# A change to a kernel

A Trainium2 kernel in raw Bass. Each change is traced through the code before it is run; then its result is given, and at the end why.

## The inputs

From the reference program:

~~~python
D_MODEL = 1024
BATCH = 1
SEQ = 256
DEPTH = 1
HEAD_DIM = 64
N_HEADS_A = 8
N_KV_A = 2
GQA_GROUP = N_HEADS_A // N_KV_A
N_HEADS_B = 8
WIDTH_A = N_HEADS_A * HEAD_DIM
WIDTH_B = N_HEADS_B * HEAD_DIM
KV_WIDTH_A = N_KV_A * HEAD_DIM
IN_WIDTH = WIDTH_A + 2 * KV_WIDTH_A + 3 * WIDTH_B
D_FF = 2816
CONV_WIDTH = 3
GRID_W = 64
ROPE_THETA = 10000.0
ROPE_AXIS_DIM = HEAD_DIM // 2
Q_BLOCK = 128
DIL_BLOCK = 64
DILATED_PATTERNS = ((128, 1), (512, 4), (2048, 16))
NORM_EPS = 1e-6
NEG_INF = -1e30
DEPTH_2 = 2
CTX_LEN = 256
ATT_HEADS = 8
ATT_HEAD_DIM = 64
ATT_QK_DIM = ATT_HEADS * 2 * ATT_HEAD_DIM
ATT_V_DIM = ATT_HEADS * 2 * ATT_HEAD_DIM
ROPE_BASE = 10000.0
ROPE_PAIRS = ATT_HEAD_DIM // 4
SSD_D_INNER = 2 * D_MODEL
SSD_HEAD_DIM = 64
SSD_HEADS = SSD_D_INNER // SSD_HEAD_DIM
SSD_GROUPS = 8
SSD_STATE = 128
SSD_CONV = 5
SSD_CHUNK = 128
SSD_CONV_DIM = SSD_D_INNER + 2 * SSD_GROUPS * SSD_STATE
D_FF_2 = 4 * D_MODEL
N_BRANCH = 2
N_MOD = 6
_drawn_inputs = setup_inputs
def setup_inputs(seed=0):
    out = dict(first_inputs(seed))
    for name, value in second_inputs(seed + 1).items():
        if name != "x":
            out[name + "_2"] = value
    return out
def setup_inputs(seed=0):
    import zlib
    import numpy as np
    out = dict(_drawn_inputs(seed))
    spreads = {}
    factors = {'conv_b': 4.52,
     'norm_mix_g_2': 4.553,
     'conv_b_2': 8.0,
     'ssd_d_2': 8.0,
     'ssd_norm_g_2': 7.683,
     'lambda_q1_2': 4.79,
     'lambda_k1_2': 8.0,
     'lambda_q2_2': 8.0,
     'lambda_k2_2': 8.0,
     'attn_subln_g_2': 8.0}
    for name, (base, spread) in spreads.items():
        noise = np.random.default_rng([zlib.crc32(name.encode()), seed]).standard_normal(out[name].shape)
        drawn = base * np.exp(spread * noise) if base else spread * noise
        out[name] = __import__('jax').numpy.asarray(drawn.astype(out[name].dtype))
    for name, factor in factors.items():
        out[name] = (out[name] * factor).astype(out[name].dtype)
    return out
~~~

## The kernel

This version passes the check below. Parts that the changes do not touch are left out, as marked.

~~~python
from contextlib import ExitStack, contextmanager
import numpy as np
import concourse.bass as bass
from concourse import mybir
F32 = mybir.dt.float32
F32R = mybir.dt.float32r
ALU = mybir.AluOpType
ACT = mybir.ActivationFunctionType
AX = mybir.AxisListType
P = 128
SEQ = 256
T = 2 * SEQ
# ... lines 13 to 34 left out
def shape_constants():
# ... lines 36 to 48 left out
    col = np.tile(np.arange(64, dtype=np.float32), 4)
# ... lines 50 to 52 left out
    for p in range(P):
        d = p % HD
        ang1[p] = (row if d < 32 else col) * inv[d % 16]
        e = p % 32
        ang2[p] = (row if e < 16 else col) * inv[e % 16]
# ... lines 58 to 76 left out
    def made(self, sem, k=1):
        self.skip(sem, k)
        return sem, k
    def need(self, sem, k=1):
        self.skip(sem, k)
        return sem, self.value(sem)
# ... lines 83 to 96 left out
def two_blocks(nc, a, const, out):
    with ExitStack() as ctx:
# ... lines 99 to 106 left out
        with ExitStack() as plain:
# ... lines 108 to 116 left out
            big2 = work("big2", 8192)
# ... lines 118 to 121 left out
        def view(buf, at, *dims):
            n = int(np.prod(dims))
            flat = buf[:, at:at + n]
            if len(dims) == 1:
                return flat
            if len(dims) == 2:
                return flat.rearrange("p (a b) -> p a b", a=dims[0])
            return flat.rearrange("p (a b c) -> p a b c", a=dims[0], b=dims[1])
# ... lines 130 to 161 left out
        vstage = view(big2, 7 * T * 2, n_stage, P)
        V = sb("V", [P, n_rows])
        def col(name, j=0):
            return V[:, rows[name] + j:rows[name] + j + 1]
# ... lines 166 to 175 left out
        mod = sb("mod", [P, N_MOD, 2])
        mod_in = sb("mod_in", [P, N_MOD, 2])
        ctanh_b = sb("ctanh_b", [P, T])
        amix = sb("amix", [P, KT, 2])
        amlp = sb("amlp", [P, KT, 2])
        hgate = sb("hgate", [P, KT, 2])
        eps = sb("eps", [P, 1])
        spare = sb("spare", [P, 1])
        stat = sb("stat", [P, 256])
        by_head = sb("by_head", [P, TT, 7 * SSD_HEADS])
        dt, dta, wst = (by_head[:, :, n * 64:(n + 1) * 64] for n in range(3))
        of_group = sb("of_group", [P, TT, 7, GH])
        edec = sb("edec", [P, TT, 192])
        rms = ctanh_b[:, :]
        xin = view(mid_o, 0, TT, D)
        x_squares = view(mid_a, D, LT, D)
        x_diag = view(mid_a, 0, LT, P)
        x_sums, x_rms, x_rstd, x_gain = (stat[:, n:n + k] for n, k in ((196, LT), (198, LT), (200, LT), (212, KT)))
        V_TURNS = -(-n_stage // 4)
        X_TURNS = KT // 2
        SETUP_TURNS = X_TURNS + 1 + X_TURNS + V_TURNS
        const_loaded, tables_loaded, ctx_loaded, gain_loaded, vec_loaded, small_loaded = map(
            sem, ("const_loaded", "tables_loaded", "ctx_loaded", "gain_loaded", "vec_loaded", "small_loaded"))
        x_loaded = [sem(f"x_loaded{t}") for t in range(LT)]
        slot_loaded = [sem(f"slot_loaded{s}") for s in range(SLOTS)]
        mod_ready = sem("mod_ready")
        mod_copied = sem("mod_copied")
        mod_read = sem("mod_read")
        tile_ready = sem("tile_ready")
        act_freed = sem("act_freed")
        dve_freed = sem("dve_freed")
        turned = sem("turned")
        turned_freed = sem("turned_freed")
        fence = sem("fence")
        act_step = sem("act_step")
        dve_step = sem("dve_step")
        pool_step = sem("pool_step")
        squares, mean_sq, rms_ready, scaled = map(sem, ("squares", "mean_sq", "rms_ready", "scaled"))
        sq_summed, rms_diag, rms_spread = map(sem, ("sq_summed", "rms_diag", "rms_spread"))
        vec_ready, lam_sum, lam_exp, cond_tanh, cond_ready, mods_ready = map(
            sem, ("vec_ready", "lam_sum", "lam_exp", "cond_tanh", "cond_ready", "mods_ready"))
        head_sq, head_ms, head_rms, head_normed, rot_ready, rot_done = map(
            sem, ("head_sq", "head_ms", "head_rms", "head_normed", "rot_ready", "rot_done"))
        s_ready, max_ready, p_ready, a_ready, t_ready, at_ready, o_ready, o_done = map(
            sem, ("s_ready", "max_ready", "p_ready", "a_ready", "t_ready", "at_ready", "o_ready", "o_done"))
        y_squared, y_summed, tok_rms, tok_scaled = map(sem, ("y_squared", "y_summed", "tok_rms", "tok_scaled"))
        conv_mid, taps_done, gate_act = map(sem, ("conv_mid", "taps_done", "gate_act"))
        dt_abs, dt_exp, dt_one, dt_ln, dta_ready, dec_ready, dec_exp = map(
            sem, ("dt_abs", "dt_exp", "dt_one", "dt_ln", "dta_ready", "dec_ready", "dec_exp"))
        conv_tanh, chan_ready, z_tanh = map(sem, ("conv_tanh", "chan_ready", "z_tanh"))
        dta_rounded, dta_split = map(sem, ("dta_rounded", "dta_split"))
        tok_turned, tok_ready, cb_ready, cb_masked, seg_in, seg_ready, e_ready, dtu_ready, m_ready = map(
            sem, ("tok_turned", "tok_ready", "cb_ready", "cb_masked", "seg_in", "seg_ready", "e_ready",
                  "dtu_ready", "m_ready"))
        xw_ready, xd_ready, st_ready, hin_ready, y_ready, y_done = map(
            sem, ("xw_ready", "xd_ready", "st_ready", "hin_ready", "y_ready", "y_done"))
        split_ready = sem("split_ready")
        round_ready = sem("round_ready")
        hi_ready = sem("hi_ready")
        lo_ready = sem("lo_ready")
        put_aside = sem("put_aside")
        half_aside = [sem(f"half_aside{n}") for n in range(2)]
        taken_back = sem("taken_back")
        relu_ready, squared = map(sem, ("relu_ready", "squared"))
        gated, out_ready, stored = map(sem, ("gated", "out_ready", "stored"))
        slab_loaded, slab_freed, slab_used, first_slab, up_slabs = [], [], [], {}, []
        def part_of_slab(at, n, kt, width):
            return view(R, at[n % len(at)], kt, width)
        def lo_slab(s, kt, width):
            return view(R, AT["ring"] + s * SLAB, kt, width)
        x_aside, merged_aside = (nc.dram_tensor(name, (P, KT * T), F32, kind="Internal").ap()
                                 for name in ("x_aside", "merged_aside"))
        def aside(buf, cols):
            return buf[:, 0:KT * cols].rearrange("p (k n) -> p k n", k=KT)
        block = ctx.enter_context(nc.Block())
        def tiles(w):
            return w.rearrange("(k p) n -> p k n", p=P)
        w_in, w_out, w_up, w_down = (tiles(a[n]) for n in ("w_in", "w_out", "w_up", "w_down"))
        def of_layer(name, l):
            return tiles(a[name][l])
# ... lines 256 to 262 stand in the diff
        mix1 = view(mid_a, 0, KT, SEQ)
        cv1 = view(big2, 0, 2, 2, SEQ)
        qT = [view(big1, 0, KT, T), view(big1, 0, KT, SEQ)]
        kT = view(big1, KT * T, KT, T)
        v2 = view(mid_v, 0, TT, D)
        rot2 = edec[:, :, :].rearrange("p t n -> p (t n)")[:, 0:2 * SEQ].rearrange("p (a b) -> p a b", a=2)
        mod_rows = rot2
        o2 = view(mid_o, 0, TT, D)
        prob = view(big2, 0, 2, 2 * T)
        amat = view(big2, 4 * T, 2, T)
        amatT = view(big2, 6 * T, 2, T)
        atmp = view(big2, 8 * T, 2, T)
        yg = view(big2, 0, TT, SSD_IN)
        junk = view(mid_v, 0, SSD_IN)
        squares_out = lam_in[:, 0, :, :].rearrange("p a b -> p (a b)")
        merged = [view(mid_a, 0, KT, T), view(mid_a, 0, KT, SEQ)]
        gs = xT
        x_back = [view(big2, KT * T, KT, T), view(big2, KT * T, KT, SEQ)]
        y_diag = view(K, 9 * P, TT, P)
        def slabs_at(*names):
            return [AT[name] + n * SLAB for name in names for n in range(2)]
        mix_at = [slabs_at("big2"), [AT["mid_a"] + SLAB, AT["big1"] + SLAB] + slabs_at("big2")]
        first_q = [slabs_at("mid_v"), [AT["mid_a"] + SLAB, AT["mid_a"]]]
        gate_at = [slabs_at("big2"), [AT["big1"] + 2 * SLAB, AT["big1"] + 3 * SLAB] + slabs_at("big2")]
        mlp_at = [slabs_at("mid_o"), slabs_at("mid_a") + [AT["mid_o"] + SLAB, AT["mid_o"]]]
        first_mlp = [[AT["big1"] + 2 * SLAB, AT["big1"] + 3 * SLAB], mlp_at[1][0:2]]
        out_sq = [view(big1, 0, KT, T), view(mid_v, SLAB, KT, SEQ)]
        h_hi, h_lo = view(R, AT["mid_o"], KT, T), view(R, AT["big2"] + KT * T, KT, T)
        def by_layer(name, tiles_n, at=0):
            return [view(R, AT[name] + at, tiles_n, T), view(R, AT[name] + at, tiles_n, SEQ)]
        att_hi, att_lo = by_layer("big1", KT), by_layer("big1", KT, KT * T)
        y_hi = by_layer("big1", YT)
        def y_lo(l, f):
            cols = T if l == 0 else SEQ
            return view(R, (AT["mid_v"] if f < KT else AT["mid_a"]) + f % KT * cols, cols)
        hs_hi, hs_lo = view(R, AT["mid_o"], KT, T), view(R, AT["hT"], KT, T)
        def half_hi(s):
            return AT["ring"] + s * SLAB + SLAB // 2
        def group_hi(s, q):
            return half_hi(s) if q < 2 else AT["xT"] + (q - 2) * SLAB
        back = [view(mid_o, 0, KT, T), view(mid_o, 0, KT, SEQ)]
        merged_hi, merged_lo = by_layer("hT", KT), by_layer("mid_o", KT)
        hm_hi = [view(R, AT["mid_v"], KT, T), view(R, AT["mid_v"], KT, SEQ)]
        hm_lo = view(R, AT["hT"], KT, T)
        ffn_hi, ffn_lo = view(R, AT["big1"], FFT, SEQ), view(R, AT["big2"] + 8 * SEQ, FFT, SEQ)
        up_at = slabs_at("mid_o") + [AT["mid_a"]]
        up_rest_at = [AT["mid_a"] + SLAB, AT["mid_v"] + SLAB, AT["big1"] + 3 * SLAB]
        down_at = slabs_at("mid_a", "mid_o")
        hid_hi, hid_lo = ([view(R, AT[big], YT, T), view(R, AT[big], HIDT, SEQ)] for big in ("big1", "big2"))
        chans = [[view(mid_a, 4 * T * (n ^ l), 4, T) for n in range(2)] for l in range(LAYERS)]
        at = 9 * P
        ctanh = [K[:, at:at + T], ctanh_b[:, :]]
        sz = [view(big1, 7168, TT, GW), view(K, at + 4 * SEQ, TT, GW)]
        xtok = view(big1, 0, TT, GW)
        btok = view(big1, 1024, TT, P)
        cb_lo = view(big1, 1536, TT, P)
        cb_up = view(big1, 2048, TT, P)
        seg_parts = [[view(R, AT["big1"] + 2560 + (2 * d + n) * GH * P, GH * P) for n in range(2)] for d in range(2)]
        dta_hi = view(R, AT["big1"] + 2560, TT, 64)
        dta_parts = [view(mid_v, 3328, TT, 64), view(big1, 5632, TT, 64)]
        tri = [view(R, AT["big1"] + 5888 + n * P, P) for n in range(2)]
        ex = view(big1, 4608, 2, GH * P)
        dt_up = view(big1, 6144, 2, GH * P)
        xw = view(mid_v, 0, 6, GW)
        hin = view(mid_v, 1536, 6, GW)
        ys = view(mid_v, 3072, GW)
        xd = view(mid_v, 3584, 2, GW)
        dtx = [view(big2, KT * T + n * 256, TT, 2 * SSD_HEADS) for n in range(6)]
        def y_chunks(l):
            return range(TT) if l == 0 else range(LT)
        F_STATES = [2, 3, 0]
        B_STATES = [3, 2, 1]
        HF = {3: 0, 0: 1, 1: 2}
        HB = {2: 3, 1: 4, 0: 5}
        def units2(l):
            return [(h, q) for h in range(HEADS) for q in range(TT if l == 0 else LT)]
        UNITS1 = [(kind, hp, q) for kind in "AB" for hp in range(4) for q in range(LT)]
        EARLY, LATE = 12, 12
        def spread(units, first, count):
            at = {}
# ... lines 343 to 348 left out
        def _(sp):
# ... lines 350 to 492 left out
            res = view(big2, 0, LT, D)
# ... lines 494 to 500 left out
        def _(pe):
# ... lines 502 to 697 left out
            def head_squares(n):
                pe.wait_ge(*c.need(head_sq, 2))
                if n >= 4:
                    pe.wait_ge(*c.need(head_rms))
                pe.matmul(PS[:, 4 + n % 4, :], heads, sq1[:, 2 * n:2 * n + 2, :], start=True, stop=True)\
# ... lines 703 to 721 left out
            pe.wait_ge(*c.need(head_normed, 6))
            for n in range(3):
                pe.matmul(PS[:, 4 + n, :], turn1, raw1[:, 2 * n:2 * n + 2, :], start=True, stop=True).then_inc(*c.made(rot_ready))
# ... lines 725 to 729 left out
            c.skip(head_rms, 4)
            def scores1(u):
                kind, hp, q = UNITS1[u]
                if u == UNITS1.index(("B", 0, 0)):
                    pe.wait_ge(*c.need(head_normed, 8))
                if u >= 2:
                    pe.wait_ge(*c.need(p_ready))
                for e in range(2):
# ... lines 738 to 740 left out
                    mm = pe.matmul(PS[:, 2 * (u % 2) + e, 0:SEQ], raw1[r, tq, q * P:(q + 1) * P], raw1[r, tk, :],
# ... lines 742 to 1087 left out
        def _(act):
# ... lines 1089 to 1158 left out
            def unload_head(j):
# ... lines 1160 to 1162 left out
                act.activation(sq1[:, j, :], PS[:, b, 0:SEQ], ACT.Square).then_inc(*c.made(head_sq))
                act.activation(raw1[:, j, :], PS[:, b, 0:SEQ], ACT.Copy).then_inc(*c.made(act_freed))
            def head_roots(n):
                act.wait_ge(*c.need(head_ms))
                act.activation(sq1[:, 2 * n:2 * n + 2, :], PS[:, 4 + n % 4, :].rearrange("p (a b) -> p a b", a=2), ACT.Sqrt,
                               scale=1.0 / HD, bias=eps[:, 0:1]).then_inc(*c.made(head_rms))
# ... lines 1169 to 1218 left out
            for f in range(KT):
                turned_to(mix1[:, f, :], SEQ, col("outa_norm_g", f) if f < 4 else col("outb_norm_g", f - 4))
# ... lines 1221 to 1234 left out
            def taps(j):
                for e in range(2):
                    b = (tile0 + 2 * j + e) % 4
                    act.wait_ge(*c.need(tile_ready))
                    act.activation(cv1[:, j % 2, e, :], PS[:, b, 0:SEQ], ACT.Identity, scale=col("conv_w", 44 + 22 * e + j),
                                   bias=col("conv_b", 22 * e + j)).then_inc(*c.made(conv_mid))
# ... lines 1241 to 1254 left out
            for l in range(LAYERS):
# ... lines 1256 to 1346 left out
                for f in range(KT):
                    turned_to(att_hi[l][:, f, :], q_cols, col("attn_subln_g_2", l), hi_ready)
# ... lines 1349 to 1542 left out
                for f in range(YT):
                    turned_to(y_hi[l][:, f, :], q_cols, col("ssd_norm_g_2", l * YT + f), hi_ready)
# ... lines 1545 to 1611 left out
            res = view(big2, 0, LT, D)
# ... lines 1613 to 1621 left out
        def _(dve):
# ... lines 1623 to 1628 left out
            def settle(sem=None):
                dve.wait_ge(*c.sofar(sem or dve_step))
            def step(ins):
                return ins.then_inc(*c.made(dve_step))
# ... lines 1633 to 1636 left out
            def norm(gain, cols, rest=None):
                dve.wait_ge(*c.need(rms_ready))
                rstd = PS[:, 4, :]
                if cols == T:
                    step(dve.reciprocal(stat[:, 208:208 + TT], stat[:, 204:204 + TT]))
# ... lines 1642 to 1646 left out
                else:
                    step(dve.reciprocal(rstd[:, 0:cols], rstd[:, 0:cols]))
# ... lines 1649 to 1709 left out
                step(dve.scalar_tensor_tensor(out=dst[:, :, :], in0=mod[:, m0:m0 + KT, :], scalar=1.0, in1=bc(V[:, g0:g0 + KT], 2),
                                              op0=ALU.add, op1=ALU.mult))
            dve.memset(eps[:, :], EPS).then_inc(*c.made(vec_ready))
            turns = [0]
            def from_turn(dst, n, parts=1):
                b = 4 + turns[0] % 4
                turns[0] += 1
                dve.wait_ge(*c.need(turned))
                src = PS[:, b, 0:n]
                dve.tensor_copy(dst, src.rearrange("p (a b) -> p a b", a=parts) if parts > 1 else src)\
                    .then_inc(*c.made(turned_freed))
            for m in range(X_TURNS):
                from_turn(xT[:, 2 * m:2 * m + 2, 0:SEQ], T, 2)
            from_turn(x_gain, KT)
            settle(turned_freed)
            dve.wait_ge(const_loaded, 16)
            dve.wait_ge(*c.need(rms_ready))
            step(dve.reciprocal(x_rstd, x_rms))
            settle()
            for t in range(LT):
                dve.tensor_scalar(x_diag[:, t, :], ident, x_rstd[:, t:t + 1], None, ALU.mult).then_inc(*c.made(rms_diag))
            dve.wait_ge(*c.need(rms_spread))
            for k in range(KT):
                dve.scalar_tensor_tensor(out=hT[:, k, 0:SEQ], in0=xT[:, k, 0:SEQ], scalar=x_gain[:, k:k + 1],
                                         in1=PS[:, 4, 0:SEQ], op0=ALU.mult, op1=ALU.mult).then_inc(*c.made(scaled))
            dve.wait_ge(small_loaded, 16 * 9 * LAYERS)
            for l in range(LAYERS):
                for n in range(2):
                    pr = view(big1, 14 * SEQ + (2 * l + n) * HD, HD)
                    step(dve.tensor_tensor(pr, lam_in[:, l, 2 * n, :], lam_in[:, l, 2 * n + 1, :], ALU.mult))
                    settle()
                    ins = dve.reduce_sum(lam_s[:, 2 * l + n:2 * l + n + 1], pr, AX.X)
                    if l == LAYERS - 1 and n == 1:
                        ins.then_inc(*c.made(lam_sum))
                    else:
                        step(ins)
            for m in range(X_TURNS):
                from_turn(xT[:, 2 * m:2 * m + 2, SEQ:T], T, 2)
            for b in range(V_TURNS):
                n = min(512, n_rows - 512 * b)
                from_turn(V[:, 512 * b:512 * b + n], n)
            dve.wait_ge(*c.need(lam_exp))
            step(dve.tensor_tensor(lam_s[:, 8:10], lam_s[:, 5:8:2], lam_s[:, 4:8:2], ALU.subtract))
            settle()
            for l in range(LAYERS):
                lam_init = 0.8 - 0.6 * float(np.exp(-0.3 * l))
                step(dve.tensor_scalar(neg_lam[:, l:l + 1], lam_s[:, 8 + l:9 + l], -lam_init, None, ALU.add))
            dve.wait_ge(*c.need(lam_exp))
            step(dve.tensor_scalar(neg_a[:, :, :], neg_a[:, :, :], -1.0, None, ALU.mult))
            dve.wait_ge(*c.need(cond_tanh))
            step(dve.scalar_tensor_tensor(out=craw[:, :, :], in0=ctan[:, :, :], scalar=1.0, in1=craw[:, :, :],
                                          op0=ALU.add, op1=ALU.mult))
            settle()
            step(dve.memset(cact[:, :, :], 0.0))
            settle()
            dve.tensor_scalar(cact[:, :, 0:2], craw[:, :, :], 0.5, None, ALU.mult).then_inc(*c.made(cond_ready))
            n_c2 = LAYERS * 6 * 32
            half_conv = V[:, rows["conv_w_2"]:rows["conv_w_2"] + n_c2]
            step(dve.tensor_scalar(half_conv, half_conv, 0.5, None, ALU.mult))
            q_gain = V[:, rows["qa_norm_g"]:rows["qa_norm_g"] + 2]
            step(dve.tensor_scalar(q_gain, q_gain, HD ** -0.5, None, ALU.mult))
            settle()
            passed(20)
            gains = ["qa_norm_g"] * 4 + ["ka_norm_g"] * 2 + ["qb_norm_g"] * 4 + ["kb_norm_g"] * 4
            def norm_heads(n):
                dve.wait_ge(*c.need(head_rms))
                step(dve.reciprocal(sq1[:, 2 * n:2 * n + 2, :], sq1[:, 2 * n:2 * n + 2, :]))
                settle()
                for j in (2 * n, 2 * n + 1):
                    dve.scalar_tensor_tensor(out=raw1[:, j, :], in0=raw1[:, j, :], scalar=col(gains[j]), in1=sq1[:, j, :],
                                             op0=ALU.mult, op1=ALU.mult).then_inc(*c.made(head_normed))
            for n in range(3):
                norm_heads(n)
            settle(head_normed)
            dve.wait_ge(tables_loaded, 16)
            for n in range(3):
                dve.wait_ge(*c.need(rot_ready))
                t2 = rot1[:, n, :].rearrange("p (a b) -> p a b", a=2)
                src = raw1[:, 2 * n:2 * n + 2, :]
                step(dve.tensor_tensor(t2, PS[:, 4 + n, :].rearrange("p (a b) -> p a b", a=2), bc_mid(sin1, 2), ALU.mult))
# ... lines 1790 to 1797 stand in the diff
                dve.wait_ge(*c.need(s_ready))
                if kind == "A":
                    src = PS[:, 2 * (u % 2):2 * (u % 2) + 2, 0:SEQ]
                else:
                    for e in range(2):
                        slope = 2.0 ** -(2 * hp + e + 1)
                        if u - 2 >= 8 and e == 0:
                            dve.wait_ge(p_ready, u - 1)
                        step(dve.scalar_tensor_tensor(out=atmp[:, u % 2, e * SEQ:(e + 1) * SEQ], in0=far[q], scalar=slope,
                                                      in1=PS[:, 2 * (u % 2) + e, 0:SEQ], op0=ALU.mult, op1=ALU.add))
                    settle()
                    src = atmp[:, u % 2, :].rearrange("p (a b) -> p a b", a=2)
                dve.tensor_reduce(stat[:, 2 * u:2 * u + 2], src, AX.X, ALU.max, negate=True).then_inc(*c.made(max_ready))
            def weights1(u):
                kind, hp, q = UNITS1[u]
                dve.wait_ge(*c.need(p_ready))
                if u >= 2:
                    dve.wait_ge(*c.need(t_ready))
                src = prob[:, u % 2, 0:T]
                dst = amat[:, u % 2, :]
                rs = stat[:, 64 + 2 * u:66 + 2 * u]
                if kind == "A":
                    dve.reciprocal(stat[:, 160 + 2 * u:162 + 2 * u], rs).then_inc(*c.made(a_ready))
                else:
                    for e in range(2):
                        r = slice(e * SEQ, (e + 1) * SEQ)
                        ins = dve.scalar_tensor_tensor(out=dst[:, r], in0=src[:, r], scalar=1.0, in1=times_seen[q],
                                                       op0=ALU.mult, op1=ALU.mult, accum_out=rs[:, e:e + 1])
                        if e:
                            ins.then_inc(*c.made(a_ready))
                    settle(a_ready)
                    step(dve.reciprocal(stat[:, 160 + 2 * u:162 + 2 * u], rs))
            def out1(u):
                kind, hp, q = UNITS1[u]
                dve.wait_ge(*c.need(o_ready))
                c0 = (0 if kind == "A" else 512) + 2 * hp * HD
                dve.tensor_tensor(o1[:, q, c0:c0 + 2 * HD].rearrange("p (a b) -> p a b", a=2),
                                  PS[:, 7, 0:2 * HD].rearrange("p (a b) -> p a b", a=2),
                                  bc(stat[:, 160 + 2 * u:162 + 2 * u], HD), ALU.mult).then_inc(*c.made(o_done))
            for u in range(n_u + 3):
                if u < n_u:
                    max1(u)
                if u >= 3:
                    out1(u - 3)
                if 1 <= u <= n_u:
# ... lines 1843 to 1848 stand in the diff
            c.skip(t_ready, 2)
            dve.wait_ge(*c.need(tok_rms))
            step(dve.reciprocal(stat[:, 144:148], stat[:, 136:140]))
            settle()
            settle(o_done)
            for t in range(LT):
                for e in range(2):
                    h = o1[:, t, e * 512:(e + 1) * 512]
                    dve.tensor_scalar(h, h, stat[:, 144 + 2 * t + e:145 + 2 * t + e], None, ALU.mult).then_inc(*c.made(tok_scaled))
            for k in range(KT):
                b = next_tile()
                dve.tensor_tensor(xT[:, k, 0:SEQ], xT[:, k, 0:SEQ], PS[:, b, 0:SEQ], ALU.add).then_inc(*c.made(dve_freed))
            norm(lambda k, e: col("norm2_g", k), SEQ,
                 lambda k: rest_of(hm_lo[:, k, 0:SEQ], PS[:, 5 + k % 3, 0:SEQ], hm_hi[1][:, k, :]))
            tile0 = tile[0]
            for j in range(FFT):
                for e in range(2):
                    b = (tile0 + 2 * j + e) % 4
                    dve.wait_ge(*c.need(conv_mid))
                    c.skip(tile_ready)
                    cv = cv1[:, j % 2, e, :]
                    step(dve.scalar_tensor_tensor(out=cv[:, 1:SEQ], in0=PS[:, b, 0:SEQ - 1], scalar=col("conv_w", 22 * e + j),
                                                  in1=cv[:, 1:SEQ], op0=ALU.mult, op1=ALU.add))
                    settle()
                    dve.scalar_tensor_tensor(out=cv[:, 0:SEQ - 1], in0=PS[:, b, 1:SEQ], scalar=col("conv_w", 88 + 22 * e + j),
                                             in1=cv[:, 0:SEQ - 1], op0=ALU.mult, op1=ALU.add).then_inc(*c.made(taps_done))
                dve.wait_ge(*c.need(gate_act))
                settle(taps_done)
                n = slice(j, j + 1)
                bg, bv = ((tile0 + 2 * j + e) % 4 for e in range(2))
                step(dve.tensor_tensor(ffn_hi[:, n, :], PS[:, bg:bg + 1, 0:SEQ], cv1[:, j % 2, 1:2, :], ALU.mult))
                dve.tensor_tensor(PS[:, bv, 0:SEQ], PS[:, bg, 0:SEQ], cv1[:, j % 2, 1, :], ALU.mult).then_inc(*c.made(dve_freed))
                settle()
                settle(dve_freed)
                dve.tensor_tensor(ffn_lo[:, n, :], PS[:, bv:bv + 1, 0:SEQ], ffn_hi[:, n, :], ALU.subtract)\
                    .then_inc(*c.made(dve_freed))
            tile[0] += 2 * FFT
            def mods_of_mix(l):
                part_of_mods(l, 0, 2 * EARLY)
                gain_of_norm(l, amix, 8, "norm_mix_g_2")
                dve.tensor_scalar(hgate[:, :, :], mod[:, 16:24, :], 0.5, None, ALU.mult).then_inc(*c.made(mods_ready))
                settle(mods_ready)
            mods_of_mix(0)
            for k in range(KT):
                b = next_tile()
                dve.tensor_tensor(xT[:, k, 0:SEQ], xT[:, k, 0:SEQ], PS[:, b, 0:SEQ], ALU.add).then_inc(*c.made(dve_freed))
            for l in range(LAYERS):
                halves = 2 if l == 0 else 1
                q_cols = halves * SEQ
                ny = len(y_chunks(l))
                def rest_of_mix(k):
                    dve.wait_ge(*c.need(hi_ready))
                    for e in range(2):
                        r = slice(e * SEQ, (e + 1) * SEQ)
                        ins = dve.scalar_tensor_tensor(out=h_lo[:, k, r], in0=PS[:, 5 + k % 3, r], scalar=mod[:, k, e:e + 1],
                                                       in1=h_hi[:, k, r], op0=ALU.add, op1=ALU.subtract)
                    ins.then_inc(*c.made(lo_ready))
                norm(lambda k, e: amix[:, k, e:e + 1], T, rest_of_mix)
                passed(8 + 8)
                for n in range(2 * KT):
                    h = (qT[l] if n < KT else kT)[:, n % KT, 0:SEQ]
                    dve.wait_ge(*c.need(rot_ready))
                    if n >= 2:
                        settle(rot_done)
                    step(dve.tensor_tensor(rot2[:, n % 2, :], PS[:, 4 + n % 4, 0:SEQ], sin2, ALU.mult))
                    step(dve.tensor_tensor(h, h, cos2, ALU.mult))
                    settle()
                    dve.tensor_tensor(h, h, rot2[:, n % 2, :], ALU.add).then_inc(*c.made(rot_done))
                passed(16 + 8)
                units = units2(l)
                n_u = len(units)
                def max2(u):
                    nk = T if units[u][1] < LT else SEQ
                    b = 2 * (u % 2)
                    dve.wait_ge(*c.need(s_ready))
                    dve.tensor_reduce(stat[:, 2 * u:2 * u + 2], PS[:, b:b + 2, 0:nk], AX.X, ALU.max, negate=True)\
                        .then_inc(*c.made(max_ready))
                def weights2(u):
                    nk = T if units[u][1] < LT else SEQ
                    dve.wait_ge(*c.need(p_ready, 2))
                    s0, s1 = (stat[:, 64 + 2 * u + e:65 + 2 * u + e] for e in range(2))
                    r0, r1 = (stat[:, 128 + 2 * u + e:129 + 2 * u + e] for e in range(2))
                    step(dve.reciprocal(stat[:, 128 + 2 * u:130 + 2 * u], stat[:, 64 + 2 * u:66 + 2 * u]))
# ... lines 1932 to 1958 left out
                step(dve.reciprocal(stat[:, 192:192 + n_st], stat[:, 224:224 + n_st]))
# ... lines 1960 to 1972 left out
                for f in range(KT):
                    rest_of_turned(att_lo[l][:, f, :], att_hi[l][:, f, :], col("attn_subln_g_2", l), q_cols)
# ... lines 1975 to 1979 left out
                step(dve.reciprocal(dtx[1][:, :, :], dtx[3][:, :, :]))
# ... lines 1981 to 2144 left out
                step(dve.reciprocal(stat[:, 192:192 + ny], stat[:, 160:160 + ny]))
# ... lines 2146 to 2148 left out
                for f in range(YT):
                    rest_of_turned(y_lo(l, f), y_hi[l][:, f, :], col("ssd_norm_g_2", l * YT + f), q_cols)
# ... lines 2151 to 2212 left out
            norm(lambda k, e: col("final_norm_g_2", k), SEQ)
# ... lines 2214 to 2409 left out
~~~

## The check

Each version is built for the chip and then run in the instruction-level simulator with its race detector on. The run must end, and the outputs must be finite and agree with the reference within bounds. A version can fail by a data race, a semaphore race, a deadlock, NaN or inf, wrong values, a read of memory that it has not written, or a refusal by the build. The simulator fills memory that was never written with NaN and refuses most reads of bytes that still belong to an earlier tile.

## Change 1, to the kernel above

~~~diff
--- before.py
+++ after.py
@@ -256,7 +256,7 @@
         def slot(s, kt, width):
             return ring[:, s, 0:kt * width].rearrange("p (k n) -> p k n", k=kt)
         raw1 = view(big1, 0, 14, SEQ)
-        sq1 = view(big2, 0, 14, SEQ)
+        sq1 = view(big2, 18 * SEQ, 14, SEQ)
         v1 = view(mid_v, 0, LT, 640)
         rot1 = view(big1, 14 * SEQ, 3, 2 * SEQ)
         o1 = view(mid_o, 0, LT, D)
@@ -1790,8 +1790,15 @@
                 step(dve.tensor_tensor(src, src, bc_mid(cos1, 2), ALU.mult))
                 settle()
                 dve.tensor_tensor(src, src, t2, ALU.add).then_inc(*c.made(rot_done))
-            for n in range(3, 7):
+            for n in range(3, 6):
                 norm_heads(n)
+            def norm_head(j):
+                if j % 2 == 0:
+                    dve.wait_ge(*c.need(head_rms))
+                step(dve.reciprocal(sq1[:, j, :], sq1[:, j, :]))
+                settle()
+                dve.scalar_tensor_tensor(out=raw1[:, j, :], in0=raw1[:, j, :], scalar=col(gains[j]), in1=sq1[:, j, :],
+                                         op0=ALU.mult, op1=ALU.mult).then_inc(*c.made(head_normed))
             n_u = len(UNITS1)
             def max1(u):
                 kind, hp, q = UNITS1[u]
@@ -1843,6 +1850,8 @@
                     weights1(u - 1)
                     settle()
                     settle(a_ready)
+                if u in (3, 5):
+                    norm_head(12 + (u - 3) // 2)
                 if u - 2 in mods_of[0]:
                     copy_mods(mods_of[0][u - 2])
             settle(mod_read)
~~~

### Trace

1. The diff, in order.
- `sq1` moves inside `big2` from element 0 to element `18 * SEQ` = 4608, same shape [14, 256].
- On DVE, `for n in range(3, 7)` becomes `range(3, 6)`, so heads 12 and 13 leave the block before the attention loop. `norm_head(j)` is added: a wait on `head_rms` for even j, one `dve_step`, a settle, one `head_normed`, touching `sq1[:, j, :]` and `raw1[:, j, :]`.
- In the unit loop, `norm_head(12)` is issued at u=3 and `norm_head(13)` at u=5, after `weights1(u-1)` and its settles and before `copy_mods`.

2. Does the moved view fit? 4608 + 14*256 = 8192, and `work("big2", 8192)` has 8192. Passing views such as `x_back[0]` (4096 + 8*512 = 8192) end at the same element, so the unit is consistent. The last head tile is 7936..8191: inside by exactly zero spare.

3. Who else uses elements 4608..8191? Head j lies at 4608 + 256j. `vstage` begins at 7*512*2 = 7168, which is where head 10 begins. Could ACT write `sq1[:, 10, :]` while the stage is still being read? `vstage` holds the vector rows read by the V turns on PE. In the printed DVE order, those turns are taken by `from_turn(V...)` before the head work. ACT first writes a head from a projected tile in PSUM, a PE result. The gains and scaled `q_gain` come from V, filled by those turns. The exact PE lines are left out. The V turns precede the projection of heads 10 to 13, and TensorE matmuls start and complete in program order by the Trainium skill's TensorE page, so such a tile signal also covers the turns.

4. Attention views: `prob` is 0..2047, `amat` 2048..3071, `amatT` 3072..4095, `atmp` 4096..5119. Does `atmp` hit live squares? `atmp[:, 1, :]` is 4608..5119, exactly heads 0 and 1. It is written only for kind B, first at odd u=9. Heads 0 and 1 were consumed by `norm_heads(0)`, followed by `settle(head_normed)`. ACT's writes there are covered by DVE's `head_rms` wait, and ACT's roots had in turn waited for `head_ms`, PE's product reading these squares. All three accessors are ordered before u=9.

5. Heads 12 and 13 are 7680..8191, disjoint from every attention view. Under the old offset they would have been 3072..3583, inside `amatT`; the move removes that. Later occupants: `cv1` is 0..1023, `ffn_lo` 2048..7679, slabs of `big2` at 0 and SLAB. `mid_a` holds two slabs in KT*T = 4096, giving SLAB = 2048, so slabs reach 4095. `h_lo`, `x_back` and `dtx` start at 4096 but belong to the second block, after the attention loop's DVE work. No printed writer meets the two live heads in u=0..5.

6. `head_rms` counts. ACT makes seven, one per pair. DVE took 3 in the first loop, now 3 in `range(3, 6)`, then one at j=12: value 7. j=13 takes none, and its squares were rooted in the same instruction as head 12's. Heads 12 and 13 of `raw1` were copied by ACT before `head_roots(6)` reads their squares' mean. ScalarE is strict FIFO in the Trainium skill, so value 7 covers the copies as well.

7. `head_normed` counts: 6 + 6 + 1 + 1 = 14. PE takes 6, then at u=8 `c.need(head_normed, 8)` asks for 14. Are the consumers protected? `raw1` heads 12 and 13 are the last two `kb` tiles, per `gains`. They belong to B units with hp=2 and 3, u=12 onward, all behind the wait at u=8. An A unit uses only qa and ka heads 0..5.

8. Can the wait at u=8 close a cycle? PE stops at `scores1(8)` until DVE finishes u=5. For that DVE needs `s_ready` through unit 5, `o_ready` of unit 2, and the `p_ready` and `t_ready` of `weights1(4)`. In the old order, `scores1(8)` also waited for `p_ready` of unit 6, which needs `max1(6)`, which DVE issues after all of iteration u=5. Between PE's `head_normed` wait and that `p_ready` wait nothing is issued. So whatever iteration u=5 needs from PE already stands ahead of both waits, and the same unit 6 chain covers ACT. No new cycle. The new `head_rms` wait at u=3 depends on work preceding the attention in ACT and PE queues.

9. Does removing the wait for value 7 before `max1(0)` uncover a PSUM access? `head_roots(6)` reads bank 4 + 6%4 = 6, and PE does `c.skip(head_rms, 4)` rather than waiting. `scores1(2)` waits for `p_ready` of unit 0, which covers the PE work behind it, and formerly work behind `a_ready(0)` was covered through DVE. Now DVE makes `a_ready(0)` only after `p_ready` of unit 0, made by ACT after `head_roots(6)` in a strict FIFO queue. `max_ready(0)` is the only earlier signal of the attention loop that DVE sends, and it goes to ACT. A PE write that precedes every one of these signals had no cover from DVE before either, so the diff does not alter it.

10. DVE neighbours. Inside `norm_head`, `step(reciprocal)` then `settle()` orders the in-place reciprocal before the `scalar_tensor_tensor` that reads it. This wait is required, since the Trainium skill's VectorE page says DRAIN does not make a same-engine read-after-write safe. The product writes only `raw1[:, j, :]`, which no DVE instruction reads afterwards. The added `dve_step` (two instead of one for the last pair) goes through `c.made`, and `settle` takes the count so far. The literal `dve.wait_ge(p_ready, u - 1)` counts another semaphore and is unchanged.

11. Operands and values. `reciprocal` on [128, 256] and the product with a [P,1] gain are SBUF fp32 and start at partition 0, like the old ones. `col(gains[12])` and `col(gains[13])` are `kb_norm_g`, the gains the old loop used. u runs 0..18, so both 3 and 5 occur once, mapping to 12 and 13. The arithmetic is unchanged, only split in two.

12. Weighing: no count, range or order found broken. The riskiest access is the late write of `raw1` heads 12 and 13 beside PE's attention reads; PE's wait for `head_normed` 14 before unit 8 closes it. The next is `sq1` over `vstage`, closed by PE order ahead of the projection of heads 10 to 13, with some lines left out. The forecast is that the kernel still gives the same values and passes.

Verdict before the run: it passes the check (chance of passing: 88 in 100).

### Result

The version passed the check. It also gave the right result on a Trainium2 chip.

## Why change 1 passed

A near version failed with a data race:

~~~text
RaceCondition: Single-core race (core 0)
WRITE(big2) without proper synchronization with prior op WRITE(big2) which is DVE instruction #76, but this WRITE is only synchronized with DVE instructions through #73.
Prior Instruction I-18251 : DVE Reciprocal wait:S[head_rms]>=7 out=[dt.float32@big2_set+3072:[[8192, 128], [1, 256]]] in=[dt.float32@big2_set+3072:[[8192, 128], [1, 256]]]  update:S[dve_step]++1
Current Instruction I-14328 : ACT Activation wait:S[o_ready]>=1 out=[dt.float32@big2_set+3072:[[8192, 128], [1, 512]]] in=[dt.float32@PS_set+3072:[[4096, 128], [1, 512]], 0, 1, 0] func=ActivationFunctionType.Copy  update:S[at_ready]++1
~~~

From that version to this one:

~~~diff
--- before.py
+++ after.py
@@ -257,5 +257,5 @@
             return ring[:, s, 0:kt * width].rearrange("p (k n) -> p k n", k=kt)
         raw1 = view(big1, 0, 14, SEQ)
-        sq1 = view(big2, 0, 14, SEQ)
+        sq1 = view(big2, 18 * SEQ, 14, SEQ)
         v1 = view(mid_v, 0, LT, 640)
         rot1 = view(big1, 14 * SEQ, 3, 2 * SEQ)
~~~

The risk lies in the squares of heads 12 and 13, which now stay live until u=3 and u=5 while attention uses `big2`. With `sq1 = view(big2, 18 * SEQ, 14, SEQ)` they occupy elements 7680 to 8191. The attention buffers are `prob` 0 to 2047, `amat` 2048 to 3071, `amatT` 3072 to 4095 and `atmp` 4096 to 5119. `atmp` meets only heads 0 and 1, consumed by `norm_heads(0)` before the loop.

The near version differs in that line alone. At offset 0, head 12 is 3072 to 3327 and head 13 is 3328 to 3583, inside slot 0 of `amatT` (3072 to 3583). Its message pairs the DVE Reciprocal with `head_rms` >= 7 on 256 elements at 3072, which is `norm_head(12)`, with an ACT Copy of 512 elements to 3072 that updates `at_ready`, likely the `amatT` copy of unit 2. ACT was synchronized with DVE only through #73, and the Reciprocal is #76.

The kernel before the change had offset 0 too, but `range(3, 7)` finished every head before `max1(0)`, so ACT's attention work followed through `max_ready`.

PE's `pe.wait_ge(*c.need(head_normed, 8))` asks for 6 + 8 = 14 and guards the late `raw1` writes. The rule comes from the message: overlapping writes on two engines need proper synchronization.

The trace in hindsight. The forecast was right. Step 5 decided it: it put heads 12 and 13 at 7680..8191 and noted 3072..3583, inside `amatT`, for the old offset, the place of the near version's race. Step 9 is false in "`max_ready(0)` is the only earlier signal": iteration u=1 calls `max1(1)` before `weights1(0)`, so `max_ready` of units 0 and 1 both precede `a_ready(0)`. Its conclusion is unaffected. Step 12 ranked the `raw1` write above the `big2` overlap. Steps 3, 6, 7 and 9 rested partly on left-out PE or ACT lines (V turns, projection order, the `raw1` indices); the pass settles these for the simulator, and the chip result was right.

To carry over. When a change moves the last use of a scratch view later on one engine, list every view of the same buffer that is read or written in the new live range, by that engine too, and compare element ranges, slot by slot.
